# A change to a kernel

A Trainium2 kernel in raw Bass. Each change is traced through the code before it is run; then its result is given, and at the end why.

## The inputs

From the reference program:

~~~python
D_MODEL = 2048
BATCH = 1
SEQ = 256
DEPTH = 2
DEC_BATCH = 8
DEC_SEQ = 8
PAST_LEN = 256
PAGE_SIZE = 128
N_A_LAYERS = DEPTH // 2
N_B_LAYERS = DEPTH - N_A_LAYERS
POOL_WINDOWS = (2, 4, 8, 16)
N_POOL_GROUPS = len(POOL_WINDOWS)
POOL_GROUP_DIM = D_MODEL // N_POOL_GROUPS
POOL_BUF = max(POOL_WINDOWS) - 1
HEAD_DIM = 128
N_HEADS = D_MODEL // HEAD_DIM
N_KV_HEADS = 4
GQA_GROUP = N_HEADS // N_KV_HEADS
N_BRANCH = 3
CMP_BLOCK = 32
CMP_STRIDE = 16
CMP_HIDDEN = HEAD_DIM
SLC_BLOCK = 64
N_SELECT = 16
WINDOW = 512
WIN_QBLOCK = 128
SEL_QBLOCK = 16
N_BUCKETS = 32
MAX_DISTANCE = 128
D_FF = -(-8 * D_MODEL // (3 * 256)) * 256
RMS_EPS = 1e-6
SEL_BIG = 1e3
NEG_INF = -1e30
kernel_name = 'yoco_pool_nsa_decoder_step'
_drawn_inputs = setup_inputs
def setup_inputs(seed: int = 0) -> dict:
    key = jax.random.key(seed)
    ks = jax.random.split(key, 24)
    f32 = jnp.float32
    n_pages = PAST_LEN // PAGE_SIZE
    n_phys = -(-5 * DEC_BATCH * n_pages // 4)
    win_buf = min(WINDOW, PAST_LEN)
    qcols = N_HEADS * HEAD_DIM + N_BRANCH * N_HEADS
    kvcols = N_BRANCH * 2 * N_KV_HEADS * HEAD_DIM
    def nrm(k, shape, scale=1.0):
        return scale * jax.random.normal(k, shape, f32)
    perm = jax.random.permutation(ks[6], n_phys)
    page_table = perm[:DEC_BATCH * n_pages].reshape(DEC_BATCH, n_pages).astype(jnp.int32)
    return {
        'x_prompt': nrm(ks[0], (BATCH, SEQ, D_MODEL)),
        'x_sample': nrm(ks[1], (DEC_BATCH, DEC_SEQ, D_MODEL)),
        'state_pool': nrm(ks[2], (N_A_LAYERS, DEC_BATCH, POOL_BUF, D_MODEL)),
        'cache_cmp_kv': nrm(ks[3], (n_phys, PAGE_SIZE, 2, N_KV_HEADS, HEAD_DIM)),
        'cache_slc_kv': nrm(ks[4], (n_phys, PAGE_SIZE, 2, N_KV_HEADS, HEAD_DIM)),
        'state_win_kv': nrm(ks[5], (DEC_BATCH, win_buf, 2, N_KV_HEADS, HEAD_DIM)),
        'page_table': page_table,
        'norms': 1.0 + nrm(ks[7], (DEPTH, 4, D_MODEL), 0.05),
        'w_pool': nrm(ks[8], (N_A_LAYERS, N_POOL_GROUPS, POOL_GROUP_DIM, POOL_GROUP_DIM), POOL_GROUP_DIM ** -0.5),
        'pool_scale': 1.0 + nrm(ks[9], (N_A_LAYERS, D_MODEL), 0.1),
        'kv_norm': 1.0 + nrm(ks[10], (D_MODEL,), 0.05),
        'w_kv': nrm(ks[11], (D_MODEL, kvcols), D_MODEL ** -0.5),
        'cmp_pos': nrm(ks[12], (2, CMP_BLOCK, HEAD_DIM), 0.1),
        'cmp_w1': nrm(ks[13], (2, CMP_BLOCK, HEAD_DIM, CMP_HIDDEN), (CMP_BLOCK * HEAD_DIM) ** -0.5),
        'cmp_b1': nrm(ks[14], (2, CMP_HIDDEN), 0.01),
        'cmp_w2': nrm(ks[15], (2, CMP_HIDDEN, HEAD_DIM), CMP_HIDDEN ** -0.5),
        'w_q': nrm(ks[16], (N_B_LAYERS, D_MODEL, qcols), D_MODEL ** -0.5),
        'w_o': nrm(ks[17], (N_B_LAYERS, N_HEADS * HEAD_DIM, D_MODEL), (N_HEADS * HEAD_DIM) ** -0.5),
        'rel_bias': nrm(ks[18], (N_BUCKETS, N_HEADS), 0.2),
        'w_ffn_in': nrm(ks[19], (DEPTH, D_MODEL, 2 * D_FF), D_MODEL ** -0.5),
        'w_ffn_out': nrm(ks[20], (DEPTH, D_FF, D_MODEL), D_FF ** -0.5),
    }
def setup_inputs(seed=0):
    import zlib
    import numpy as np
    out = dict(_drawn_inputs(seed))
    spreads = {}
    factors = {'cmp_b1': 8.0}
    for name, (base, spread) in spreads.items():
        noise = np.random.default_rng([zlib.crc32(name.encode()), seed]).standard_normal(out[name].shape)
        drawn = base * np.exp(spread * noise) if base else spread * noise
        out[name] = __import__('jax').numpy.asarray(drawn.astype(out[name].dtype))
    for name, factor in factors.items():
        out[name] = (out[name] * factor).astype(out[name].dtype)
    return out
~~~

## The kernel

This version passes the check below. Parts that the changes do not touch are left out, as marked.

~~~python
from contextlib import ExitStack
import numpy as np
import concourse.bass as bass
from concourse import mybir
F32 = mybir.dt.float32
F32R = mybir.dt.float32r
I32 = mybir.dt.int32
ALU = mybir.AluOpType
ACT = mybir.ActivationFunctionType
AX = mybir.AxisListType
P = 128
D = 2048
KT = D // P
SEQ, DB, DS = 256, 8, 8
NS = DB * DS
NT = SEQ + NS
PAST = 256
PAGE = 128
NPG = PAST // PAGE
# ... lines 20 to 23 left out
BUF = 15
EXT_P = BUF + SEQ
EXT_B = BUF + DS
EXT = EXT_P + DB * EXT_B
NG = 4
GC = KT // NG
NH, NKV, HD = 16, 4, 128
# ... lines 31 to 33 left out
CB, CS = 32, 16
NCMP = (PAST - CB) // CS + 1
# ... lines 36 to 40 left out
NEW = NS
PW = KT * P
PO = HQ * P
P_POOL, P_FFN0 = 0, NG
# ... lines 45 to 47 left out
P_Q = P_KV + N_KVT
N_QT = NH + 1
P_WO = P_Q + N_QT
P_FFN1 = P_WO + KT
TOFF = KT - NG
C_ID, C_IM, C_HS, C_INV, C_RV = 0, 128, 192, 192 + 3 * 128, 192 + 3 * 128 + NG * NT
# ... lines 54 to 58 left out
    lo = (nc.sbuf_base + 31) // 32 * 32
# ... lines 60 to 65 left out
    def at(name, where, shape, dt=F32, off=None):
        n = int(np.prod(shape[1:])) * 4
        start = used.get(where, 0) if off is None else off
        used[where] = start + (n + 31) // 32 * 32
        return nc.alloc_sbuf_tensor_at(name, list(shape), dt, offset=region[where] + start)
    at.used = used
# ... lines 72 to 74 left out
NC4 = NKV * NCMP
SPANS_S = ((0, NC4), (64, SW_S), (64 + SW_S, SW_S))
def rep(ap, n):
    return ap.unsqueeze(1).broadcast_to([ap.shape[0], n, ap.shape[1]])
# ... lines 79 to 82 left out
def build(nc, x, st, gains, consts, onehot, rel, w_pool, w_in0, w_in1, w_out0, w_out1, w_kv, w_q, w_o, flips,
          cmp_data, cmp_w1, cmp_pos, cmp_b1, cmp_w2, slc_k, slc_kv, win_k, win_kv, pages,
          y_out, pool_p_out, pool_s_out, kv_out, win_out):
    at = plan_sbuf(nc)
# ... lines 87 to 91 left out
    ext = at("ext", "HID", [P, KT, EXT], off=0)
# ... lines 93 to 101 left out
    x_hi = at("x_hi", "X", [P, KT, NT], F32R)
    x_lo = at("x_lo", "X", [P, KT, NT], F32R)
    w_raw = at("w_raw", "RAW", [P, 2, PW])
    w_lo = at("w_lo", "LO", [P, 2, PW], F32R)
    w_hi = at("w_hi", "HI", [P, 2, PW], F32R)
    NP_ALL = DB * NPG
    rowsK = (at("rowsK0", "LO", [P, NP_ALL // 2, CS, 32], off=0), at("rowsK1", "RAW", [P, NP_ALL // 2, CS, 32], off=0))
    w1K = at("w1K", "Y", [P, CB, P], off=0)
# ... lines 110 to 112 left out
    w_rawX = at("w_rawX", "X", [P, PW], off=0)
    rowsV = at("rowsV", "HID", [P, NP_ALL, CS, 32], off=0)
    stS = at("stS", "X", [P, KT, DB, BUF], off=KT * NT * 4)
    w1V = at("w1V", "Z", [P, CB, P], off=0)
    sub1 = at("sub1", "Z", [P, DB * NKV, NSUB])
# ... lines 118 to 123 stand in the diff
    fold = at("fold", "X", [P, NSEQ], off=KT * NT * 4 + 2 * 2 * P * 4)
    rowsP = at("rowsP", "X", [P, 2, NKV * SEQ], off=KT * NT * 4 + (2 * 2 * P + NSEQ) * 4)
    vP = at("vP", "RAW", [P, 2, 2, NKV * HD], off=0)
    w_rawY = at("w_rawY", "Y", [P, PW], off=0)
    pastV = at("pastV", "LO", [P, 2, 2, NKV * HD], off=0)
# ... lines 129 to 134 left out
    cst = at("cst", "S", [P, C_INV])
    few = at("few", "S", [P, 8])
    rv, epsc, epsr, b1, b1e = few[:, 0:1], few[:, 1:2], few[:, 2:3], few[:, 3:5], few[:, 5:7]
    ones = at("ones", "S", [P, P])
# ... lines 139 to 141 left out
    acc = at("acc", "S", [P, NT], off=norm_at)
    r = at("r", "S", [P, NT])
    root = acc
    sq = at("sq", "S", [P, 2, NT])
# ... lines 146 to 153 left out
    hcS = at("hcS", "S", [P, 2, DB * NKV * NCMP])
    kcS = at("kcS", "S", [P, DB * NKV * NCMP])
    sub0 = at("sub0", "S", [P, DB * NKV, NSUB])
    hcP = at("hcP", "S", [P, 2, NKV * NCMP])
    tab = at("tab", "S", [NBUCK + 1, NH])
    shared_at = at.used["S"]
# ... lines 160 to 165 stand in the diff
    gT = at("gT", "S", [P, NT])
    gP = at("gP", "S", [P, 2, 3 * NH])
    vC = hcS[:, :, :].rearrange("p c n -> p (c n)")[:, 0:DB // 2 * HD].rearrange("p (n d) -> p n d", n=DB // 2)
    oN = at("oN", "S", [P, P])
    qS = at("qS", "S", [P, DB, NH, DS])
# ... lines 171 to 176 left out
    rootT, rT = rt[:, 0:3], rt[:, 3:6]
    ident = cst[:, C_ID:C_ID + P]
    row_dram = nc.dram_tensor("bias_by_distance", (NH, NL), F32, kind="Internal").ap()
    bias_dram = nc.dram_tensor("bias_rows", (NH, P, NL), F32, kind="Internal").ap()
    ps = nc.alloc_psum_tensor("ps", [P, 8, 512], F32)
    STAT = 7
    THIRDS = 0, P, NT - P
    def group_banks(c):
# ... lines 185 to 198 stand in the diff
    row_out = sem("row_out")
    bias_in, bias_s_in = sem("bias_in"), sem("bias_s_in")
    pastK_in, pastV_in = sem("pastK_in"), sem("pastV_in")
    states_out, rows_out, win_stored, y_stored = sem("states_out"), sem("rows_out"), sem("win_stored"), sem("y_stored")
# ... lines 203 to 209 stand in the diff
    yn_made, h_made, hacc_made, hg_made = sem("yn_made"), sem("h_made"), sem("hacc_made"), sem("hg_made")
    y_pool, y_dve = sem("y_pool"), sem("y_dve")
    xhi_made, x_made, x_used = sem("xhi_made"), sem("x_made"), sem("x_used")
# ... lines 213 to 219 stand in the diff
    rowsPV_made, rowsPK_made = sem("rowsPV_made"), sem("rowsPK_made")
    brow_sum, brow_made, b1_sum, b1_made = sem("brow_sum"), sem("brow_made"), sem("b1_sum"), sem("b1_made")
    hgx_made = sem("hgx_made")
    tab_made, trow_sum, trow_made, mask_set, bias_made = (
        sem(n) for n in ("tab_made", "trow_sum", "trow_made", "mask_set", "bias_made"))
    vt_sum, vt_made, vcp_made = sem("vt_sum"), sem("vt_made"), sem("vcp_made")
    vcs_sum, vcs_made = sem("vcs_sum"), sem("vcs_made")
    g_sum, sig_made, gates_made = sem("g_sum"), sem("sig_made"), sem("gates_made")
    s_made, s_read, max_made, exp_made, rec_made, p_made = (sem(n) for n in ("s_made", "s_read", "max_made",
                                                                             "exp_made", "rec_made", "p_made"))
    t_made, pTa_made, pTb_made, o_made, ohi_made, o_read = (sem(n) for n in ("t_made", "pTa_made", "pTb_made",
# ... lines 231 to 237 left out
    UNITS = NH + DB
    Q0, Q1 = CS, CS + P + CS
    ORDER = tuple(reversed(range(NG)))
# ... lines 241 to 250 left out
    def unit(p):
        b, k = divmod(p, 3)
        return NH + b if k == 1 else 2 * b + k // 2
    def place(u):
        return 3 * (u - NH) + 1 if u >= NH else 3 * (u // 2) + 2 * (u % 2)
    def c_rows(b):
        return slice(64 * (b % 2), 64 * (b % 2) + NC4)
    def is_sample(p):
        return 0 <= p < UNITS and unit(p) >= NH
    ext_s = ext[:, :, EXT_P:EXT].rearrange("p c (b j) -> p c b j", b=DB)
    KV_PARTS = (0, 3, 6, 8, 10, 12, 16, 20, 24)
# ... lines 262 to 269 left out
    def tiles_before(c, half):
        if isinstance(half, int):
            n = c + 2 * half
            return n * GC if n <= NG else n + TOFF
        return half * 2 + (c + TOFF)
    @block.sync
    def _(sp):
        def panel(c, half, src, width):
            slot = c % 2
# ... lines 279 to 287 left out
        def across(c, src, s):
            slot = (c + s) % 2
# ... lines 290 to 308 left out
        def page(p):
            return sp.value_load(pgs[0:1, p:p + 1], min_val=0, max_val=cmp_data.shape[1] - 1)
        sp.dma_start(pgs[:, :], pages[:, :]).then_inc(pages_in, 16)
        sp.dma_start(w1K[:, 0:CS, :], cmp_w1[0, :, 0:CS, :]).then_inc(w1K_in[0], 16)
        sp.wait_ge(pages_in, 16)
        half = NP_ALL // 2
        for p in range(half):
            if p == half // 2:
                sp.dma_start(w1K[:, CS:CB, :], cmp_w1[0, :, CS:CB, :]).then_inc(w1K_in[1], 16)
            sp.dma_start(rowsK[0][:, p, :, :], cmp_data[0, page(p)]).then_inc(cmpK_in[p // (half // 2)], 16)
# ... lines 319 to 334 stand in the diff
        sp.wait_ge(mix_made, NG)
        sp.dma_start(w1V[:, :, :], cmp_w1[1]).then_inc(w1V_in, 16)
        sp.wait_ge(mix_ready, NG)
# ... lines 338 to 392 left out
        for i in range(2, KT):
            panel(P_WO + i, 0, w_o[i], PW)
            if i < DB + 2:
                lo, hi = KV_PARTS[i - 2], KV_PARTS[i - 1]
# ... lines 397 to 408 left out
    def _(act):
        A = nc.scalar.activation
        def hi_split(c, half, width=PW, src=None):
            slot = c % 2
            src = w_raw[:, slot, 0:width] if src is None else src
            act.wait_ge(raw_in[slot], half * 16 + 16 * (c // 2 + 1))
            if not isinstance(half, int) or c + 2 * half >= 2:
                act.wait_ge(tile_made, tiles_before(c - 1, half))
            nc.scalar.copy(w_hi[:, slot, 0:width], src).then_inc(hi_made, 1)
        def tile_wait(c, half):
            act.wait_ge(tile_made, half * 2 + (c + TOFF + 1))
        def squares(m, src, ready, after=lambda i: None):
# ... lines 421 to 427 stand in the diff
            A(epsr[:, :], epsc[:, :], ACT.Sqrt)
        def rms_root(m):
            act.wait_ge(stat_made, m + 1)
            dst, src = (rootT, third_sum(m)[:, :, 0]) if m % 2 else (root[:, :], ps[:, STAT, 0:NT])
            A(dst, src, ACT.Sqrt, bias=epsc[:, 0:1], scale=1.0 / D).then_inc(root_made, 1)
# ... lines 433 to 440 left out
        def gelu(n, c, dst):
            act.wait_ge(cmp_pre, n + 1)
            act.wait_ge(b1_made, c + 1)
            A(dst.rearrange("p (a s) -> p a s", s=NCMP), sub0[:, 0:dst.shape[1] // NCMP, 0:NCMP],
              ACT.Gelu_apprx_tanh, bias=b1e[:, c:c + 1]).then_inc(cmp_hid, 1)
        def ffn(c, m, next_width, free=lambda: None, after=lambda: None):
# ... lines 447 to 489 left out
            def next_split(i):
                if i < KT - 2:
                    hi_split(o + i + 2, 0, PO)
                elif next_width and i == KT - 2:
# ... lines 494 to 501 stand in the diff
                x_high(k, g, i)
                A(y[:, i, :], h[:, i, :], ACT.Copy, scale=gn[:, g, i:i + 1]).then_inc(hg_made, 1)
                if i == 9:
                    hi_split(c + 2, 0)
                if i == 13:
                    hi_split(c + 3, 0)
            squares_pre(a, 0, 8)
            hi_split(c + 4, 0)
            squares_pre(a, 8, KT)
            hi_split(c + 5, 0)
            rms_root(m + 1)
# ... lines 513 to 518 stand in the diff
            for k in range(GC):
                i = ORDER[n] * GC + k
                dst = hg_front[:, (n - 1) * GC + k, :] if n else hg_back[:, k, :]
                A(dst, h[:, i, :], ACT.Copy, scale=gn[:, 0, i:i + 1]).then_inc(hgx_made, 1)
        def histories(lo, hi):
            nc.scalar.copy(ext_s[:, lo:hi, :, 0:BUF], stS[:, lo:hi, :, :]).then_inc(st_set, 1)
        for q in range(4):
            act.wait_ge(x_in[q], 16)
            nc.scalar.square(sq_all[:, q, :], h[:, q * GC:(q + 1) * GC, :].rearrange("p c t -> p (c t)")).then_inc(sqx_made, 1)
            if q == 3:
                act.dma_start(stS[:, :, :, :], st[:, :, :, :]).then_inc(st_in, 16)
# ... lines 530 to 536 stand in the diff
        def save_states(n):
            c = slice(ORDER[n] * GC, (ORDER[n] + 1) * GC)
            act.wait_ge(ext_made, n + 1)
            nc.scalar.copy(stP[:, c, :], ext[:, c, SEQ:EXT_P])
            nc.scalar.copy(stS[:, c, :, :], ext_s[:, c, :, DS:EXT_B]).then_inc(ext_saved, 1)
# ... lines 542 to 546 left out
        def feature(t):
            return ORDER[t // GC] * GC + t % GC
        def pool_tile(t):
# ... lines 550 to 561 stand in the diff
        act.wait_ge(st_set, 1)
        save_states(0)
# ... lines 564 to 566 left out
        act.wait_ge(st_set, 2)
        save_states(1)
# ... lines 569 to 575 stand in the diff
            pool_tile(t)
        act.wait_ge(lo_made, 2)
# ... lines 578 to 585 left out
        act.wait_ge(pages_in, 16)
        act.wait_ge(mix_ready, NG)
        act.wait_ge(states_out, 32)
        for t in range(2 * GC, 3 * GC):
            pool_tile(t)
# ... lines 591 to 603 stand in the diff
        act.wait_ge(vcs_sum, 1)
        for n in range(2):
            last = nc.scalar.copy(vC[c_rows(n), :, :], ps[c_rows(n), 5, :].rearrange("p (n d) -> p n d", d=HD))
# ... lines 607 to 654 left out
        def out_high(p):
            u, bank = unit(p), 6 + p % 2
# ... lines 657 to 663 left out
        def page(p):
            return act.value_load(pgs[0:1, p:p + 1], min_val=0, max_val=slc_kv.shape[0] - 1)
        def out_rows(p):
            act.wait_ge(o_made, p + 1)
            nc.scalar.copy(oN[:, :], ps[:, 6 + p % 2, 0:P]).then_inc(oN_made, 1)
            b = unit(p) - NH + 1
            if b < DB:
                act.wait_ge(o_made, place(NH + b - 1) + 1)
# ... lines 672 to 693 stand in the diff
        squares(5, y, lambda i: act.wait_ge(bank_read[(P_WO + i) % 2], (P_WO + i + TOFF) // 2 + 1),
                lambda i: hi_split(P_WO + i + 2, 0) if i < KT - 1 else None)
        post_and_pre(2, 5, 3, 6, P_FFN1)
# ... lines 697 to 699 left out
    def _(dve):
        V = nc.vector
        chain = [0]
        def link(ins):
            chain[0] += 1
            ins.then_inc(dve_chain, 1)
            dve.wait_ge(dve_chain, chain[0])
        def lo_split(c, half, width=PW, src=None):
            slot = c % 2
            src = w_raw[:, slot, 0:width] if src is None else src
            dve.wait_ge(hi_made, half * 2 + (c + 1))
            V.tensor_tensor(w_lo[:, slot, 0:width], src,
                            w_hi[:, slot, 0:width].bitcast(F32), ALU.subtract).then_inc(lo_made, 1)
        def tile_wait(c, half):
            dve.wait_ge(tile_made, half * 2 + (c + TOFF + 1))
        def rms_recip(m):
            dve.wait_ge(root_made, m + 1)
            if m % 2:
                V.reciprocal(rT, rootT).then_inc(r_made, 1)
                dve.wait_ge(rb_made, m // 2 + 1)
            else:
                V.reciprocal(r[:, :], root[:, :]).then_inc(r_made, 1)
                dve.wait_ge(r_made, m + 1)
        def x_low(k, g, i):
# ... lines 724 to 730 stand in the diff
            def add(i):
                dve.wait_ge(yn_made, 16 * a + i + 1)
# ... lines 733 to 738 stand in the diff
                    lo_split(c + 3, 0)
            rms_recip(m)
            for i in range(KT):
                if i > lag:
                    dve.wait_ge(h_made, KT * a + i - lag)
                V.scalar_tensor_tensor(out=t_add(i), in0=y[:, i, :], scalar=gn[:, g, i:i + 1],
                                       in1=r_post(c), op0=ALU.mult, op1=ALU.mult).then_inc(yn_made, 1)
                if i == 0 or i > lag:
                    add(max(i - lag, 0))
            if lag:
                add(KT - 1)
            for i in range(2, KT):
                if i == 8:
                    lo_split(c + 4, 0)
                dve.wait_ge(sq_made, 16 * m + i + 1)
                if i >= 4:
                    dve.wait_ge(hacc_made, (KT - 2) * a + i - 3)
                total = (acc, r)[i % 2][:, :]
                V.tensor_tensor(total, total, sq[:, i % 2, :], ALU.add).then_inc(hacc_made, 1)
            lo_split(c + 5, 0)
            rms_recip(m + 1)
        def last_norm(a, m, g):
# ... lines 761 to 763 left out
            def add(i):
# ... lines 765 to 784 left out
        link(V.tensor_tensor(sq_all[:, 1, :], sq_all[:, 0, :], sq_all[:, 3, :], ALU.add))
        link(V.tensor_tensor(sq_all[:, 3, 0:2 * NT], sq_all[:, 1, 0:2 * NT], sq_all[:, 1, 2 * NT:4 * NT], ALU.add))
        V.tensor_tensor(acc[:, :], sq_all[:, 3, 0:NT], sq_all[:, 3, NT:2 * NT], ALU.add).then_inc(x_sum, 1)
        def inputs(n):
# ... lines 789 to 796 stand in the diff
        def mix_low(n):
            g = ORDER[n]
# ... lines 799 to 804 left out
        def sample_means(n):
            g = ORDER[n]
            w = 2 ** (g + 1)
            src, bufs = ext_s[:, g * GC:(g + 1) * GC, :, :], (winA, winB)
# ... lines 809 to 813 left out
            for m in range(g + 1):
                d, dst = 2 ** m, bufs[m % 2][:, :, :].rearrange("p c (b j) -> p c b j", b=DB)
                lo = BUF - (w - 2 * d)
                link(V.tensor_tensor(dst[:, :, :, lo:EXT_B], src[:, :, :, lo:EXT_B], src[:, :, :, lo - d:EXT_B - d], ALU.add))
                src = dst
# ... lines 819 to 823 left out
        def prompt_means(n, between=lambda m: None):
# ... lines 825 to 827 left out
            bufs, lo = (postA, postB), BUF
# ... lines 829 to 835 left out
            for m in range(1, g + 1):
                d, src, dst = 2 ** m, bufs[1 - m % 2], bufs[m % 2]
# ... lines 838 to 844 left out
        def cmp_join(n, bank, nseq, pages_apart):
# ... lines 846 to 859 left out
            V.tensor_tensor(sub0[:, 0:nseq, 0:NCMP], sub0[:, 0:nseq, 0:NCMP], s1[:, 0:nseq, 1:NSUB],
                            ALU.add).then_inc(cmp_pre, 1)
        def bias_rows(c, bank):
            dve.wait_ge(brow_sum, c + 1)
            V.tensor_copy(brow[:, :], ps[:, bank, 0:P]).then_inc(brow_made, 1)
        def split_between(m):
# ... lines 866 to 896 stand in the diff
        dve.wait_ge(b1_sum, 1)
        bias_rows(1, 0)
# ... lines 899 to 907 stand in the diff
                n = pairs_before(c, q19, i)
                tile_wait(c, half)
                V.tensor_tensor(sg[:, :], ps[:, banks[0], 0:NT], r[:, :], ALU.mult).then_inc(bank_read[c % 2], 1)
# ... lines 911 to 965 left out
        def scaled(c, half, dst, bank=None):
# ... lines 967 to 1050 left out
        def scores_s(p):
            b, s3, a = unit(p) - NH, p % 3, 2 * (p % 2)
            W = PAST + NEW
# ... lines 1054 to 1080 left out
        def copy_p(p):
# ... lines 1082 to 1084 left out
            if is_sample(p):
                V.tensor_copy(pT[:, p % 2, 512:640], ps[:, 5, 0:P])
                rows = c_rows(unit(p) - NH)
# ... lines 1088 to 1091 left out
        def out_low(p):
            u, bank = unit(p), 6 + p % 2
# ... lines 1094 to 1125 left out
    def _(pool):
        G = nc.gpsimd
        def add_squares(m):
            pool.wait_ge(r_made, m)
# ... lines 1130 to 1136 stand in the diff
                pool.wait_ge(hg_made, KT * a + i + 1)
                pool.wait_ge(xhi_made, KT * k + i + 1)
                G.tensor_tensor(x_lo[:, i, :], y[:, i, :], x_hi[:, i, :].bitcast(F32), ALU.subtract).then_inc(x_made, 1)
        def clear_y(a, k):
            pool.wait_ge(x_made, KT * (k + 1))
            G.memset(y[:, :, :], 0.0).then_inc(y_zero, 1)
        def ffn(m):
# ... lines 1144 to 1148 left out
            with pool.Fori(0, NQ) as q:
# ... lines 1150 to 1152 left out
                pool.dma_start(win_out[b], win_kv[b, DS:PAST].rearrange("t c n -> t (c n)")).then_inc(win_stored, 16)
            a_pairs[0] += HT
            if m == 3:
                pool.wait_ge(cmp_pre, 2)
                pool.dma_start(oh[:, :], onehot[:, :]).then_inc(oh_in, 16)
            add_squares(m)
# ... lines 1159 to 1171 stand in the diff
        x_lows(1, 1)
        pool.wait_ge(trow_made, 1)
        pool.dma_start(row_dram[:, :], trow[:, 0:NL]).then_inc(row_out, 16)
        pool.wait_ge(row_out, 16)
        for n in range(NH // 2):
            pool.wait_ge(tile_made, P_KV + TOFF + 8 + 2 * n)
# ... lines 1178 to 1190 left out
        for p in range(UNITS):
# ... lines 1192 to 1201 left out
            else:
                W = PAST + NEW
# ... lines 1204 to 1216 left out
    def _(pe):
        M = nc.tensor.matmul
        T = nc.tensor.transpose
        def tile(c, half, kt, xh, xl, ready=None, used=None):
            slot = c % 2
            if half is None:
                pe.wait_ge(lo_made, c + 1)
            else:
                pe.wait_ge(lo_made, half * 2 + (c + 1))
                pe.wait_ge(bank_read[slot], half + (c + TOFF) // 2)
            out = ps[:, slot, 0:NT]
            for k in range(kt):
                if ready:
                    ready(k)
                wh, wl = w_hi[:, slot, k * P:(k + 1) * P], w_lo[:, slot, k * P:(k + 1) * P]
                M(out, wh, xh[:, k, :], start=(k == 0), stop=False)
                M(out, wh, xl[:, k, :], start=False, stop=False)
                last = M(out, wl, xh[:, k, :], start=False, stop=(k == kt - 1))
                if used and k < kt - 1:
                    last.then_inc(used, 1)
            last.then_inc(tile_made, 1)
# ... lines 1238 to 1240 left out
        def group(c, k):
            out = [ps[:, b, 0:NT] for b in group_banks(c)]
            for s in range(GC):
                slot = (c + s) % 2
# ... lines 1245 to 1258 left out
        def after_group(c, m, at_step=4, before=lambda: None):
            def sums(k):
                if k == at_step:
                    before()
                    pre_sum(m)
            tile(c + 4, None, KT, x_hi, x_lo, sums)
# ... lines 1265 to 1287 stand in the diff
            M(ps[:, STAT, 0:NT], ones[:, :], r[:, :], start=False, stop=True).then_inc(stat_made, 1)
        def x_ready(k):
            return lambda i: pe.wait_ge(x_made, 16 * k + i + 1)
# ... lines 1291 to 1311 left out
        def compress(bank, w1, rows, half, j):
            w = NP_ALL * 16
            return M(ps[:, bank + j // CS, half * w:(half + 1) * w], w1[:, j, :], rows[:, :, j % CS, :],
                     start=(j % CS == 0), stop=(j % CS == CS - 1))
# ... lines 1316 to 1321 left out
        def turn_bias(bank, c):
            pe.wait_ge(brow_made, c + 1)
            M(ps[:, bank, P:P + 1], brow[:, :], ones[:, 0:1], start=True, stop=True).then_inc(b1_sum, 1)
# ... lines 1325 to 1331 stand in the diff
        stay_warm(16)
        pe.wait_ge(w1K_in[0], 16)
        pe.wait_ge(cmpK_in[0], 16 * (NP_ALL // 4))
        keys(0, 0, CS)
        pe.wait_ge(w1K_in[1], 16)
        keys(0, CS, CB)
        pe.wait_ge(cmpK_in[1], 16 * (NP_ALL // 4))
# ... lines 1339 to 1352 stand in the diff
            pe.wait_ge(lo_made, s + 1)
            pe.wait_ge(mix_ready, s + 1)
# ... lines 1355 to 1366 left out
        pe.wait_ge(bank_read[0], KT // 2)
        pos_bias(0, 1, w1V)
        def values(half, lo, hi):
            n = NP_ALL // 2
            pe.wait_ge(cmpV_in[half], 16 * n)
# ... lines 1372 to 1387 stand in the diff
        across_rows(3, P_KV)
        pe.wait_ge(cmp_hid, 2)
        for b in range(DB):
            last = M(ps[c_rows(b), 5, b // 2 * HD:(b // 2 + 1) * HD], hcS[:, 1, b * NC4:(b + 1) * NC4], w2[:, 1, :],
# ... lines 1392 to 1411 left out
        def crow_part(c, w1, lo, hi):
            halves = w1[:, :, :].rearrange("p (a j) f -> p a j f", a=2)
            for j in range(lo, hi):
                for n in range(2):
                    o, q = n * NKV * SEQ // 2 + j, 64 * (j % 2) + 32 * n
                    rows = rowsP[:, c, o:o + NKV * SEQ // 2 - CS + 1:CS]
# ... lines 1418 to 1426 left out
        def turn_values(n):
            br, t = n // 2, n % 2
            for v in range(NKV):
                src = kv_tile((br + 1) * 2 * NKV + NKV + v)[:, t * P:(t + 1) * P]
# ... lines 1431 to 1444 left out
        for br in range(NBR):
# ... lines 1446 to 1462 left out
        def new_values():
            pe.wait_ge(vt_made, 2)
            for br in range(2):
                for v in range(NKV):
                    src = kv_tile((br + 1) * 2 * NKV + NKV + v)[:, SEQ:NT]
                    last = M(ps[br * NS:(br + 1) * NS, 5, v * HD:(v + 1) * HD], src, ident, start=True, stop=True)
            last.then_inc(vt_sum, 1)
        def kT(br, v):
            return kv_tile((br + 1) * 2 * NKV + v)
        def scores(p):
# ... lines 1473 to 1475 left out
            if u < NH:
# ... lines 1477 to 1481 left out
                M(ps[:, a + 1, Q1:Q1 + SEQ], q1, kT(1, v)[:, 0:SEQ], start=True, stop=True).then_inc(s_made, 1)
                return
            b = u - NH
            if b == 0:
                pe.wait_ge(qS_made, 1)
# ... lines 1487 to 1492 stand in the diff
                    M(ps[rows, a + br, 0:PAST], q, pastK[:, br, v, :], start=True, stop=True)
# ... lines 1494 to 1502 stand in the diff
                pe.wait_ge(pTa_made, p)
                pe.wait_ge(pTb_made, p)
            o = sc[:, p % 3, :]
            if not is_sample(p):
# ... lines 1507 to 1513 left out
            W = PAST + NEW
            for br in range(2):
                for t in range(2):
                    n = br * 2 + t
                    lo = 64 + br * (W + NEW) + t * P
# ... lines 1519 to 1524 left out
        def outputs(p):
            u, bank = unit(p), 6 + p % 2
            pe.wait_ge(pTa_made, p + 1)
            pe.wait_ge(pTb_made, p + 1)
            if p >= 2:
                pe.wait_ge(o_read, p - 1)
            t = pT[:, p % 2, :]
            if u < NH:
                v = slice((u // GQ) * HD, (u // GQ + 1) * HD)
                O = ps[:, bank, 0:SEQ]
                M(O, vP[:, 0, 0, v], t[:, 0:256], start=True, stop=False)
                M(O, vP[:, 1, 0, v], t[:, 256:512], start=False, stop=False)
                M(O, vCP[:, v], t[:, 768:1024], start=False, stop=False)
                M(O[:, P:SEQ], vP[:, 0, 1, v], t[:, 512:640], start=False, stop=False)
                M(O[:, P:SEQ], vP[:, 1, 1, v], t[:, 640:768], start=False, stop=True).then_inc(o_made, 1)
                return
            b = u - NH
            pe.wait_ge(pastV_in, 48 * (b + 1))
            if b == 0:
                pe.wait_ge(vcs_made, 1)
            def head(n):
                return slice(n * HD, (n + 1) * HD), ps[32 * n:32 * n + 32, bank, 0:HD]
            for br in range(2):
                for k in range(2):
                    for n in range(NKV):
                        v, O = head(n)
                        c0 = (br * 2 + k) * P + 32 * n
                        M(O, t[:, c0:c0 + 32], pastV[:, br, k, v], start=(br == 0 and k == 0), stop=False)
            for n in range(NKV):
                v, O = head(n)
                M(O, t[:, 512 + 32 * n:544 + 32 * n], vN[:, v], start=False, stop=False)
            M(ps[:, bank, 0:HD], t[c_rows(b), 768:896], vC[c_rows(b), b // 2, :], start=False, stop=True).then_inc(o_made, 1)
        def turn_outputs(p):
            pe.wait_ge(oN_made, unit(p) - NH + 1)
            T(ps[:, 6 + p % 2, P:2 * P], oN[:, :], ident).then_inc(oN_sum, 1)
        for s in range(UNITS + 4):
# ... lines 1561 to 1564 left out
            if s == 1:
                new_values()
# ... lines 1567 to 1580 stand in the diff
        stay_warm(1)
        across_rows(5, P_FFN1)
# ... lines 1583 to 1601 left out
    for br in range(NBR):
# ... lines 1603 to 1630 left out
    consts, hot, flip = shape_constants()
# ... lines 1632 to 1675 left out
~~~

## The check

Each version is built for the chip and then run in the instruction-level simulator with its race detector on. The run must end, and the outputs must be finite and agree with the reference within bounds. A version can fail by a data race, a semaphore race, a deadlock, NaN or inf, wrong values, a read of memory that it has not written, or a refusal by the build. The simulator fills memory that was never written with NaN and refuses most reads of bytes that still belong to an earlier tile.

## Change 1, to the kernel above

~~~diff
--- before.py
+++ after.py
@@ -118,6 +118,7 @@
     brow = at("brow", "Z", [P, P])
     winA = at("winA", "Z", [P, GC, DB * EXT_B], off=0)
     winB = at("winB", "Z", [P, GC, DB * EXT_B])
+    sq_wide = at("sq_wide", "X", [P, 2 * KT * NT], off=0)
     w1Kp = at("w1Kp", "RAW", [P, CB, P], off=0)
     w1Vp = at("w1Vp", "Z", [P, CB, P], off=0)
     crow = at("crow", "X", [P, 2, 2 * P], off=KT * NT * 4)
@@ -160,6 +161,7 @@
     postA = at("postA", "S", [P, GC, BUF + SEQ])
     postB = at("postB", "S", [P, GC, BUF + SEQ])
     inv = at("inv", "S", [P, NG, CS])
+    w_rawS = at("w_rawS", "S", [P, PW], off=shared_at)
     at.used["S"] = shared_at
     vCP = at("vCP", "S", [P, NKV * HD])
     biasC = at("biasC", "S", [P, 2, NH, NCMP])
@@ -185,14 +187,18 @@
         return 1 - c % 2, 2, 3, 4
     def third_sum(m):
         return ps[:, STAT - 2:STAT + 1, 0:1] if m > 1 else ps[:, STAT, 0:3].unsqueeze(2)
+    rx = ps[:, 5, 0:NT]
+    def sq_group(n):
+        lo = (KT + ORDER[n] * GC) * NT
+        return sq_wide[:, lo:lo + GC * NT].rearrange("p (c t) -> p c t", c=GC)
     def r_post(c):
         return ps[:, c % 2, 0:NT]
     sem = nc.alloc_semaphore
     x_in, const_in, st_in = [sem("x_in%d" % n) for n in range(4)], sem("const_in"), sem("st_in")
     cmp_half = sem("cmp_half")
     inv_in, w1K_in, sqx_made, x_sum = sem("inv_in"), [sem("w1K_in0"), sem("w1K_in1")], sem("sqx_made"), sem("x_sum")
-    gain_in, pos_in = sem("gain_in"), sem("pos_in")
-    pages_in, cmpK_in = sem("pages_in"), [sem("cmpK_in0"), sem("cmpK_in1"), sem("cmpK_in2")]
+    gain_in, pos_in, ident_in = sem("gain_in"), sem("pos_in"), sem("ident_in")
+    pages_in, cmpK_in = sem("pages_in"), [sem("cmpK_in%d" % n) for n in range(4)]
     w1V_in, cmpV_in = sem("w1V_in"), [sem("cmpV_in0"), sem("cmpV_in1")]
     raw_in = [sem("raw_in0"), sem("raw_in1")]
     w1Vp_in, w1Kp_in, oh_in, trow_out = sem("w1Vp_in"), sem("w1Kp_in"), sem("oh_in"), sem("trow_out")
@@ -203,7 +209,7 @@
     hi_made, lo_made, tile_made = sem("hi_made"), sem("lo_made"), sem("tile_made")
     bank_read = [sem("bank_read0"), sem("bank_read1")]
     hid_hi_made, hid_made, y_zero = sem("hid_hi_made"), sem("hid_made"), sem("y_zero")
-    set_made, acc_made = sem("set_made"), sem("acc_made")
+    set_made, acc_made, acc_sum_made = sem("set_made"), sem("acc_made"), sem("acc_sum_made")
     sq_made, stat_made, root_made, r_made = (sem(n) for n in ("sq_made", "stat_made",
                                                                        "root_made", "r_made"))
     rb_made = sem("rb_made")
@@ -213,7 +219,7 @@
     silu_made, sgr_made = sem("silu_made"), sem("sgr_made")
     st_set, ext_made, ext_saved = sem("st_set"), sem("ext_made"), sem("ext_saved")
     mix_made, mixhi_made, mix_ready = sem("mix_made"), sem("mixhi_made"), sem("mix_ready")
-    inputs_made, pooled = sem("inputs_made"), sem("pooled")
+    pooled, pad_set, rx_made = sem("pooled"), sem("pad_set"), sem("rx_made")
     cmp_sum, cmp_pre, cmp_hid, kc_sum, kc_made = (sem(n) for n in ("cmp_sum", "cmp_pre", "cmp_hid", "kc_sum",
                                                                    "kc_made"))
     crow_sum, crow_made, fold_made = sem("crow_sum"), sem("crow_made"), sem("fold_made")
@@ -319,16 +325,14 @@
         for i in range(4):
             sp.dma_start(h[:, i * GC:(i + 1) * GC, :], x[:, i * GC:(i + 1) * GC, :]).then_inc(x_in[i], 16)
         for p in range(half):
-            sp.dma_start(rowsK[1][:, p, :, :], cmp_data[0, page(half + p)]).then_inc(cmpK_in[2], 16)
+            sp.dma_start(rowsK[1][:, p, :, :], cmp_data[0, page(half + p)]).then_inc(cmpK_in[2 + p // (half // 2)], 16)
+        sp.dma_start(w_rawS[:, :], w_pool[ORDER[1]]).then_inc(raw_in[1], 16)
         sp.wait_ge(stat_made, 1)
         sp.dma_start(w_rawX[:, :], w_pool[ORDER[0]]).then_inc(raw_in[0], 16)
-        sp.dma_start(cst[:, :], consts[:, 0:C_INV]).then_inc(const_in, 16)
         sp.dma_start(rv[:, :], consts[:, C_RV:C_RV + 1], allow_slow_non_contiguous=True).then_inc(const_in, 16)
         sp.dma_start(b1[:, :], cmp_b1[:, :]).then_inc(const_in, 16)
         sp.dma_start(w2[:, :, :], cmp_w2[:, :, :]).then_inc(const_in, 16)
         sp.dma_start(tab[0:NBUCK, :], rel[:, :]).then_inc(const_in, 16)
-        sp.wait_ge(lo_made, 1)
-        sp.dma_start(w_rawX[:, :], w_pool[ORDER[1]]).then_inc(raw_in[1], 16)
         sp.wait_ge(cmp_sum, 1)
         panel(2, 0, w_pool[ORDER[2]], PW)
         panel(3, 0, w_pool[ORDER[3]], PW)
@@ -421,7 +425,7 @@
             for i in range(KT):
                 ready(i)
                 if i >= 2:
-                    act.wait_ge(acc_made, KT * (m // 2) + i)
+                    act.wait_ge(acc_made, KT * (m // 2 - 1) + i)
                 nc.scalar.square(sq[:, i % 2, :], src[:, i, :]).then_inc(sq_made, 1)
                 after(i)
         def sqrt_table():
@@ -494,8 +498,12 @@
                     hi_split(o + i + 2, 0, next_width)
             sqrt_table()
             squares(m, y, lambda i: act.wait_ge(bank_read[(o + i) % 2], (o + i + TOFF) // 2 + 1), next_split)
-        def post_and_pre(a, m, k, g, c):
+        def first_hidden():
+            gelu(0, 0, hcS[:, 0, :])
+            sqrt_table()
+        def post_and_pre(a, m, k, g, c, behind_root=lambda: None):
             rms_root(m)
+            behind_root()
             hi_split(c + 1, 0)
             for i in range(KT):
                 act.wait_ge(h_made, KT * a + i + 1)
@@ -513,6 +521,7 @@
         act.dma_start(gn[:, :, :], gains[:, :, :]).then_inc(gain_in, 16)
         act.dma_start(inv[:, :, :], consts[:, C_INV:C_RV].rearrange("p (g t) -> p g t", g=NG)[:, :, 0:CS]).then_inc(inv_in, 16)
         act.dma_start(pos[:, :, :], cmp_pos[:, :, :]).then_inc(pos_in, 16)
+        act.dma_start(cst[:, :], consts[:, 0:C_INV]).then_inc(ident_in, 16)
         act.wait_ge(set_made, 1)
         sqrt_table()
         def gained(n):
@@ -530,7 +539,8 @@
         act.wait_ge(gain_in, 16)
         gained(0)
         gained(1)
-        rms_root(0)
+        act.wait_ge(stat_made, 1)
+        A(rootT, ps[:, STAT, 0:3], ACT.Sqrt, bias=epsc[:, 0:1], scale=1.0 / D).then_inc(root_made, 1)
         gained(2)
         act.wait_ge(st_in, 16)
         histories(3 * GC, KT)
@@ -550,12 +560,12 @@
             act.wait_ge(tile_made, t + 1)
             n = feature(t)
             A(y[:, n, :], ps[:, t % 2, 0:NT], ACT.Copy, scale=gn[:, G_POOL, n:n + 1]).then_inc(bank_read[t % 2], 1)
-        def square_y(t):
-            act.wait_ge(pooled, t // GC + 1)
-            act.wait_ge(bank_read[t % 2], t // 2 + 1)
-            if t >= 2:
-                act.wait_ge(acc_made, t)
-            nc.scalar.square(sq[:, t % 2, :], y[:, feature(t), :]).then_inc(sq_made, 1)
+        def squares_y(n):
+            act.wait_ge(pooled, n + 1)
+            for b_ in range(2):
+                act.wait_ge(bank_read[b_], (n + 1) * GC // 2)
+            c = slice(ORDER[n] * GC, (ORDER[n] + 1) * GC)
+            nc.scalar.square(sq_group(n), y[:, c, :]).then_inc(sq_made, GC)
         def past_values(p):
             at_page = act.value_load(pgs[0:1, p:p + 1], min_val=0, max_val=cmp_data.shape[1] - 1)
             act.dma_start(rowsV[:, p, :, :], cmp_data[1, at_page]).then_inc(cmpV_in[0], 16)
@@ -569,7 +579,7 @@
         save_states(2)
         hi_split(0, 0, src=w_rawX[:, :])
         save_states(3)
-        hi_split(1, 0, src=w_rawX[:, :])
+        hi_split(1, 0, src=w_rawS[:, :])
         pool_tile(0)
         mix_high(1)
         for t in range(1, GC):
@@ -591,13 +601,12 @@
             past_values(2 * (t - 2 * GC) + 1)
         for n in range(GC):
             pool_tile(3 * GC + n)
-            square_y(n)
-        for t in range(GC, KT):
-            square_y(t)
+            if n == 1:
+                squares_y(0)
+        for n in range(1, NG):
+            squares_y(n)
         hi_split(P_FFN0, 0)
-        gelu(0, 0, hcS[:, 0, :])
-        sqrt_table()
-        post_and_pre(0, 1, 0, 2, P_FFN0)
+        post_and_pre(0, 1, 0, 2, P_FFN0, first_hidden)
         ffn(P_FFN0, 3, PW, after=lambda: gelu(1, 1, hcS[:, 1, :]))
         post_and_pre(1, 3, 1, G_KV, P_KV)
         hi_split(P_KV + 6, 0)
@@ -672,22 +681,32 @@
                 for n in range(NPG):
                     act.dma_start(pastV[:, 0, n, :], slc_kv[page(b * NPG + n), :, 1, :]).then_inc(pastV_in, 16)
                 act.dma_start(pastV[:, 1, :, :], win_kv[b, :, 1, :].rearrange("(t p) n -> p t n", p=P)).then_inc(pastV_in, 16)
+        def hi_half(n):
+            slot, part = P_WO % 2, slice(n * PW // 2, (n + 1) * PW // 2)
+            if n == 0:
+                act.wait_ge(raw_in[slot], 16 * (P_WO // 2 + 1))
+                act.wait_ge(tile_made, tiles_before(P_WO - 1, 0))
+                act.wait_ge(s_read, place(NH // 2 - 1) + 1)
+            last = nc.scalar.copy(w_hi[:, slot, part], w_raw[:, slot, part])
+            if n:
+                last.then_inc(hi_made, 1)
         for s in range(UNITS + 4):
             if s >= 4:
                 out_high(s - 4)
+            if s == UNITS + 1:
+                out_rows(s - 3)
             if 2 <= s < UNITS + 2:
                 copy_p(s - 2)
             if s < UNITS:
                 exps(s)
+            if s in (UNITS - 3, UNITS - 2):
+                hi_half(s - (UNITS - 3))
             if s == 0:
                 act.wait_ge(vt_sum, 5)
                 nc.scalar.copy(vN[:, :], ps[:, 5, :]).then_inc(vt_made, 1)
-            if is_sample(s - 3):
+            if s <= UNITS and is_sample(s - 3):
                 out_rows(s - 3)
-            if s == UNITS:
-                act.wait_ge(s_read, place(NH // 2 - 1) + 1)
-                hi_split(P_WO, 0)
-            if s == UNITS + 1:
+            if s == UNITS + 2:
                 act.wait_ge(s_read, UNITS)
                 hi_split(P_WO + 1, 0, src=w_rawY[:, :])
         sqrt_table()
@@ -724,7 +743,7 @@
             dve.wait_ge(xhi_made, 16 * k + i + 1)
             V.scalar_tensor_tensor(out=x_lo[:, i, :], in0=h[:, i, :], scalar=gn[:, g, i:i + 1],
                                    in1=x_hi[:, i, :].bitcast(F32), op0=ALU.mult, op1=ALU.subtract).then_inc(x_made, 1)
-        def post_norm(a, m, g, c):
+        def post_norm(a, m, g, c, at_seven=lambda: None):
             lag = 0 if c == P_FFN0 else 1
             def t_add(i):
                 return ps[:, STAT - i % 2 * lag, 0:NT]
@@ -733,6 +752,8 @@
                 V.tensor_tensor(h[:, i, :], h[:, i, :], t_add(i), ALU.add).then_inc(h_made, 1)
                 if i == 2:
                     lo_split(c + 1, 0)
+                if i == 7:
+                    at_seven()
                 if i == 11:
                     lo_split(c + 2, 0)
                 if i == 15:
@@ -789,8 +810,8 @@
             c = slice(ORDER[n] * GC, (ORDER[n] + 1) * GC)
             src = hg_front[:, (n - 1) * GC:n * GC, :] if n else hg_back
             dve.wait_ge(hgx_made, (n + 1) * GC)
-            V.tensor_tensor(ext[:, c, BUF:EXT_P], src[:, :, 0:SEQ], rep(r[:, 0:SEQ], GC), ALU.mult)
-            rs = rep(r[:, SEQ:NT], GC).rearrange("p c (b j) -> p c b j", b=DB)
+            V.tensor_tensor(ext[:, c, BUF:EXT_P], src[:, :, 0:SEQ], rep(rx[:, 0:SEQ], GC), ALU.mult)
+            rs = rep(rx[:, SEQ:NT], GC).rearrange("p c (b j) -> p c b j", b=DB)
             V.tensor_tensor(ext_s[:, c, :, BUF:EXT_B], src[:, :, SEQ:NT].rearrange("p c (b j) -> p c b j", b=DB), rs,
                             ALU.mult).then_inc(ext_made, 1)
             dve.wait_ge(ext_made, n + 1)
@@ -866,31 +887,43 @@
             if m == 0:
                 lo_split(3, 0)
         bias_rows(0, 4)
-        rms_recip(0)
+        dve.wait_ge(root_made, 1)
+        V.reciprocal(rT, rootT).then_inc(r_made, 1)
+        dve.wait_ge(rx_made, 1)
         inputs(0)
         sample_means(0)
         inputs(1)
         inputs(2)
         mix_low(0)
-        inputs(3)
         dve.wait_ge(cmp_half, 1)
         lo_split(0, 0, src=w_rawX[:, :])
+        inputs(3)
         sample_means(1)
         mix_low(1)
-        lo_split(1, 0, src=w_rawX[:, :])
+        lo_split(1, 0, src=w_rawS[:, :])
         sample_means(2)
         mix_low(2)
         sample_means(3)
         lo_split(2, 0)
         mix_low(3)
+        dve.wait_ge(pad_set, 1)
         prompt_means(0, split_between)
         for n in range(1, NG):
             prompt_means(n)
+        dve.wait_ge(sq_made, 2 * GC)
+        link(V.tensor_tensor(sq_group(1), sq_group(0), sq_group(1), ALU.add))
+        dve.wait_ge(sq_made, 3 * GC)
+        link(V.tensor_tensor(sq_group(2), sq_group(1), sq_group(2), ALU.add))
+        dve.wait_ge(sq_made, 4 * GC)
+        link(V.tensor_tensor(sq_group(3), sq_group(2), sq_group(3), ALU.add))
+        two = sq_group(3)
+        link(V.tensor_tensor(two[:, 0:2, :], two[:, 0:2, :], two[:, 2:4, :], ALU.add))
+        V.tensor_tensor(acc[:, :], two[:, 0, :], two[:, 1, :], ALU.add).then_inc(acc_sum_made, 1)
         def hidden_bias(c, col):
             dve.wait_ge(b1_sum, c + 1)
             V.scalar_tensor_tensor(out=b1e[:, c:c + 1], in0=col, scalar=1.0 / 32, in1=b1[:, c:c + 1], op0=ALU.mult,
                                    op1=ALU.add).then_inc(b1_made, 1)
-        dve.wait_ge(const_in, 16 * 5)
+        dve.wait_ge(const_in, 16 * 4)
         hidden_bias(0, ps[:, 4, P:P + 1])
         cmp_join(0, 2, DB * NKV, True)
         dve.wait_ge(brow_made, 1)
@@ -899,9 +932,10 @@
         lo_split(P_FFN0, 0)
         hidden_bias(1, ps[:, 0, P:P + 1])
         dve.wait_ge(b1_made, 2)
-        dve.wait_ge(kc_sum, 1)
-        V.tensor_copy(kcS[:, :], ps[:, 2, 0:DB * NKV * NCMP]).then_inc(kc_made, 1)
-        post_norm(0, 1, 1, P_FFN0)
+        def copy_kcS():
+            dve.wait_ge(kc_sum, 1)
+            V.tensor_copy(kcS[:, :], ps[:, 2, 0:DB * NKV * NCMP]).then_inc(kc_made, 1)
+        post_norm(0, 1, 1, P_FFN0, copy_kcS)
         def ffn(c, next_width, after=lambda: None):
             def pair(q19, i, w, banks=(c % 2, (c + 1) % 2), first=True, second=True):
                 half = q19 + i
@@ -1130,7 +1164,7 @@
             G.memset(acc[:, :], 0.0).then_inc(acc_made, 1)
             for i in range(KT - 1):
                 pool.wait_ge(sq_made, 16 * (m - 1) + i + 1)
-                pool.wait_ge(acc_made, KT * (m // 2) + i + 1)
+                pool.wait_ge(acc_made, KT * (m // 2 - 1) + i + 1)
                 G.tensor_tensor(acc[:, :], acc[:, :], sq[:, i % 2, :], ALU.add).then_inc(acc_made, 1)
         def x_lows(a, k):
             for i in range(KT):
@@ -1159,13 +1193,13 @@
         a_pairs = [0]
         G.memset(epsc[:, :], EPS).then_inc(hid_made, 1)
         G.memset(ones[:, :], 1.0)
-        G.memset(postA[:, :, 0:BUF], 0.0)
-        G.memset(postB[:, :, 0:BUF], 0.0)
         G.memset(ext[:, :, 0:BUF], 0.0).then_inc(set_made, 1)
         pool.wait_ge(ext_saved, NG)
         pool.dma_start(pool_p_out[:, :, :], stP[:, :, :]).then_inc(states_out, 16)
         pool.dma_start(pool_s_out[:, :, :, :], stS[:, :, :, :]).then_inc(states_out, 16)
-        add_squares(1)
+        pool.wait_ge(lo_made, 2)
+        G.memset(postA[:, :, 0:BUF], 0.0)
+        G.memset(postB[:, :, 0:BUF], 0.0).then_inc(pad_set, 1)
         x_lows(0, 0)
         clear_y(0, 0)
         ffn(3)
@@ -1265,23 +1299,23 @@
             pe.wait_ge(bank_read[c % 2], (c + 4 + TOFF) // 2 - 1)
             tile(c + 5, None, KT, x_hi, x_lo)
         def acc_sum(m):
-            pe.wait_ge(acc_made, KT * (m // 2 + 1))
-            for n, t in enumerate(THIRDS if m > 1 else ()):
+            pe.wait_ge(acc_made, KT * (m // 2))
+            for n, t in enumerate(THIRDS):
                 M(third_sum(m)[:, n], acc[:, t:t + P], ones[:, 0:1], start=True, stop=False)
             pe.wait_ge(sq_made, KT * m)
             for n, t in enumerate(THIRDS):
-                if m == 1:
-                    M(third_sum(m)[:, n], acc[:, t:t + P], ones[:, 0:1], start=True, stop=False)
                 last = M(third_sum(m)[:, n], sq[:, (KT - 1) % 2, t:t + P], ones[:, 0:1], start=False, stop=True)
             last.then_inc(stat_made, 1)
+        def spread_root(bank):
+            done = 0
+            for n, t in enumerate(THIRDS):
+                last = M(ps[:, bank, done:t + P], rT[:, n:n + 1].broadcast_to([P, P]), ident[:, done - t:P],
+                         start=True, stop=True)
+                done = t + P
+            return last
         def across_rows(m, c):
             pe.wait_ge(r_made, m + 1)
-            done = 0
-            for n, t in enumerate(THIRDS):
-                last = M(ps[:, c % 2, done:t + P], rT[:, n:n + 1].broadcast_to([P, P]), ident[:, done - t:P],
-                         start=True, stop=True)
-                done = t + P
-            last.then_inc(rb_made, 1)
+            spread_root(c % 2).then_inc(rb_made, 1)
         def pre_sum(m):
             pe.wait_ge(hacc_made, (KT - 2) * (m // 2))
             M(ps[:, STAT, 0:NT], ones[:, :], acc[:, :], start=True, stop=False)
@@ -1325,7 +1359,8 @@
         def keys(q, lo, hi):
             w, n = NP_ALL * 8, NP_ALL // 4
             for j in range(lo, hi):
-                last = M(ps[:, 2 + j // CS, q * w:(q + 1) * w], w1K[:, j, :], rowsK[0][:, q * n:(q + 1) * n, j % CS, :],
+                last = M(ps[:, 2 + j // CS, q * w:(q + 1) * w], w1K[:, j, :],
+                         rowsK[q // 2][:, (q % 2) * n:(q % 2 + 1) * n, j % CS, :],
                          start=(j % CS == 0), stop=(j % CS == CS - 1))
             return last
         pe.wait_ge(set_made, 1)
@@ -1339,14 +1374,20 @@
         keys(1, 0, CS)
         pe.wait_ge(pos_in, 16)
         pos_bias(4, 0, w1K)
-        keys(1, CS, CS + 4)
+        keys(1, CS, CB).then_inc(cmp_half, 1)
+        pe.wait_ge(cmpK_in[2], 16 * (NP_ALL // 4))
+        keys(2, 0, 4)
         pe.wait_ge(x_sum, 1)
-        M(ps[:, STAT, 0:NT], ones[:, :], acc[:, :], start=True, stop=True).then_inc(stat_made, 1)
-        keys(1, CS + 4, CB).then_inc(cmp_half, 1)
-        pe.wait_ge(cmpK_in[2], 16 * (NP_ALL // 2))
-        for j in range(CB):
-            last = compress(2, w1K, rowsK[1], 1, j)
-        last.then_inc(cmp_sum, 1)
+        for n, t in enumerate(THIRDS):
+            last = M(ps[:, STAT, n:n + 1], acc[:, t:t + P], ones[:, 0:1], start=True, stop=True)
+        last.then_inc(stat_made, 1)
+        keys(2, 4, 8)
+        pe.wait_ge(r_made, 1)
+        pe.wait_ge(ident_in, 16)
+        spread_root(5).then_inc(rx_made, 1)
+        keys(2, 8, CB)
+        pe.wait_ge(cmpK_in[3], 16 * (NP_ALL // 4))
+        keys(3, 0, CB).then_inc(cmp_sum, 1)
         turn_bias(4, 0)
         for s in range(NG):
             g = ORDER[s]
@@ -1372,16 +1413,21 @@
             for j in range(lo, hi):
                 last = compress(5, w1V, rowsV[:, half * n:(half + 1) * n, :, :], half, j)
             return last
-        values(0, 0, 24)
+        values(0, 0, 30)
         turn_bias(0, 1)
-        acc_sum(1)
-        values(0, 24, CB)
+        pe.wait_ge(acc_sum_made, 1)
+        for n, t in enumerate(THIRDS):
+            last = M(third_sum(1)[:, n], acc[:, t:t + P], ones[:, 0:1], start=True, stop=True)
+        last.then_inc(stat_made, 1)
+        values(0, 30, CB)
+        values(1, 0, 2)
+        pe.wait_ge(b1_made, 2)
+        across_rows(1, P_FFN0)
+        values(1, 2, 12)
         pe.wait_ge(cmp_hid, 1)
         M(ps[:, 2, 0:DB * NKV * NCMP], w2[:, 0, :], hcS[:, 0, :], start=True, stop=True).then_inc(kc_sum, 1)
-        values(1, 0, 4)
-        pe.wait_ge(b1_made, 2)
-        across_rows(1, P_FFN0)
-        values(1, 4, CB).then_inc(cmp_sum, 1)
+        values(1, 12, CB).then_inc(cmp_sum, 1)
+        pe.wait_ge(kc_made, 1)
         ffn(P_FFN0, 0, 2, 0)
         acc_sum(3)
         stay_warm(1)
@@ -1487,6 +1533,8 @@
             pe.wait_ge(pastK_in, 48 * (b + 1))
             def stacked(v):
                 return qS[:, b, v * GQ:(v + 1) * GQ, :].rearrange("p h i -> p (h i)"), slice(32 * v, 32 * v + 32)
+            M(ps[:, a, PAST + NEW:PAST + NEW + NC4], qS[:, b, :, :].rearrange("p h i -> p (h i)"),
+              kcS[:, b * NC4:(b + 1) * NC4], start=True, stop=True)
             for br in range(2):
                 for v in range(NKV):
                     q, rows = stacked(v)
@@ -1494,9 +1542,8 @@
             for br in range(2):
                 for v in range(NKV):
                     q, rows = stacked(v)
-                    M(ps[rows, a + br, PAST:PAST + NEW], q, kT(br, v)[:, SEQ:NT], start=True, stop=True)
-            M(ps[:, a, PAST + NEW:PAST + NEW + NC4], qS[:, b, :, :].rearrange("p h i -> p (h i)"),
-              kcS[:, b * NC4:(b + 1) * NC4], start=True, stop=True).then_inc(s_made, 1)
+                    last = M(ps[rows, a + br, PAST:PAST + NEW], q, kT(br, v)[:, SEQ:NT], start=True, stop=True)
+            last.then_inc(s_made, 1)
         def transposes(p):
             pe.wait_ge(p_made, p + 1)
             if p:
@@ -1567,14 +1614,22 @@
             if s == 2:
                 pe.wait_ge(vcp_made, 1)
                 pe.wait_ge(vt_made, 5)
-            if is_sample(s - 4):
+            if s >= UNITS and is_sample(s - 4):
+                turn_outputs(s - 4)
+            if 3 <= s < UNITS + 3:
+                outputs(s - 3)
+            if s < UNITS and is_sample(s - 4):
                 turn_outputs(s - 4)
             if 2 <= s < UNITS + 2:
                 transposes(s - 2)
-            if 3 <= s < UNITS + 3:
-                outputs(s - 3)
-        pe.wait_ge(o_read, UNITS)
-        with pe.Fori(0, KT // 2) as i:
+        def heads_ready(k):
+            if k == 0:
+                pe.wait_ge(o_read, UNITS - 1)
+            if k == unit(UNITS - 1):
+                pe.wait_ge(o_read, UNITS)
+        tile(P_WO, 0, KT, x_hi, x_lo, heads_ready)
+        tile(P_WO + 1, 0, KT, x_hi, x_lo)
+        with pe.Fori(1, KT // 2) as i:
             for j in range(2):
                 tile(P_WO + j, i, KT, x_hi, x_lo)
         acc_sum(5)
~~~

### Trace

1. Hunks in order.
- Layout: `sq_wide` at X offset 0; `w_rawS` at S offset `shared_at`, over postA/postB; `rx` = bank 5; `sq_group`.
- Semaphores: new `ident_in`, four `cmpK_in`, `acc_sum_made`, `pad_set`, `rx_made`; `inputs_made` gone.
- SP: keys pages split over `cmpK_in[2..3]`, `w_pool[ORDER[1]]` goes to `w_rawS` early, `cst` leaves, the `lo_made` 1 wait goes.
- ACT: `acc_made` offsets, `first_hidden`, `cst` DMA, root 0 into `rootT`, `squares_y`, `hi_half`, moved `out_rows` and `hi_split(P_WO + 1)`.
- DVE: `rx` inputs, moved `inputs(3)`, wide sums into acc, `const_in` 4, `copy_kcS` at i == 7.
- Pool: `add_squares(1)` gone, post memsets moved.
- PE: `acc_sum`, `spread_root`, keys by quarters, values reordered, scores reordered, `turn_outputs` after outputs, first two output tiles peeled.

2. `w_rawS`: does it hit live bytes? It spans 128*16*4 = 8192 bytes from `shared_at`. postA is 4*271*4 = 4336, padded to 4352; postB ends at 8688; inv begins at 8704. So inv, loaded at the start, is clear. The pads now follow `pool.wait_ge(lo_made, 2)`, which comes after `lo_split(1, 0, src=w_rawS)`, itself behind `hi_made`. DVE waits `pad_set` 1 before `prompt_means(0)`. Pool reaches there after `ext_saved` NG, which ACT gives after `inputs(3)`; no cycle.

3. raw_in: can panel 2 or 3 fill the count of the first loads? `raw_in[0]` gets w_rawX and then panel(2); the `lo_made` 1 wait between them is removed, and `cmp_sum` does not depend on hi_split(0). The body of `panel` is left out. In the old code the same question stood for `raw_in[1]` and panel(3) with only `cmp_sum` between, so its waits must lie in the unprinted lines if they exist. No printed line shows a fault; some doubt remains.

4. Keys: w = 128, q = 3 ends at column 512, so each bank is exactly filled. `rowsK[q // 2][:, (q % 2) * 4 ...]` takes four pages. Waits: 16*4 on `cmpK_in[2]` and `[3]`, each with four DMAs. In keys(2) the group opens in bank 2 at j = 0 and is interrupted after 4 and 8 only by writes to banks 7 and 5. No other start clears its bits. `cmp_half` still follows the last read of rowsK[0], guarding w_lo; `cmp_sum` follows rowsK[1].

5. Root 0: acc gives three columns of bank 7, then ACT sqrt to rootT, DVE reciprocal to rT, `r_made` 1, then PE into bank 5. Pieces: 0:128, 128:256, then t = 192, done = 256, `ident[:, 64:128]`; that maps columns 256..319 right. The ident DMA is waited by `ident_in` 16. rT is fp32 and each product has one nonzero, so the values hold. rootT and rT are next written after `stat_made` 2, well after `rx_made`.

6. Does anyone write bank 5 while DVE reads rx? PE afterwards writes banks 2, 3, 4 and pool banks 0/1; `values` writes 5 and 6, but only after the pool loop waited `mix_ready` up to 4 and `bank_read[0]` 8, both behind `inputs(3)`. One PSUM input per instruction, legal on DVE.

7. `inputs(3)` after `lo_split(0)`: DVE waits `hi_made` 1, and ACT issues hi_split(0) after `save_states(2)` (ext_made 3, already met) and before `save_states(3)`. No deadlock.

8. Wide squares. sq_group(n) occupies x_lo tiles of group ORDER[n]: 12..15 first, 0..3 last. stS covers the first 7680 bytes, tiles 0..5; ACT passed `states_out` 32 long before. Group n's PE reads are over since `bank_read` 2(n+1) on each bank means its tiles were evacuated. Where the mixes sit is left out; if they sit per group in x_lo, this closes. y is waited through `pooled` and bank_read. DVE waits 8, 12, 16 on sq_made, chain-linked, then acc. Total is 16, as before, so later `16 * (m - 1)` thresholds agree. The increment of 4 is unusual: the Trainium skill (Trainium Kernel Development and Optimization) says compute semaphores go by 1. A refusal would have to come from the builder, which no printed line shows.

9. acc_made now starts at 0: m = 3 gives 16, PE waits 16*(3//2) = 16; squares(3) waits i; m = 5: base 16, PE waits 32. Pool's `r_made` wait of 3 still holds with one increment each from root 0, 1 and 2. acc's last reader before DVE's new write finished before `stat_made` 1. Consistent.

10. Norm 1 order: PE turn_bias(0, 1) needs brow_made 2; DVE gets there after the acc sum, which needs only ACT squares. Then stat_made 2, ACT root, DVE reciprocal, across_rows into bank 0 after `b1_made` 2. DVE's i == 7 waits kc_sum; PE gives it after cmp_hid 1, from ACT's `first_hidden`, which needs cmp_pre 1 and b1_made 1, both earlier on DVE. PE's `kc_made` wait guards bank 2 before the FFN groups. DVE's t_add in bank 7 meets no PE write, as values use 5 and 6.

11. `const_in`: four DMAs remain (rv, b1, w2, tab), waited as 64. DVE has cst through rx_made. Unprinted waiters cannot be checked.

12. Attention tail. Each sample p is turned once: p = 1 at s = 5, p = 19 at s = 23, p = 22 at s = 26. outputs(s-3) before turn_outputs(s-4): it needs copies of s-3 (made at s-1) and o_read for s-5; neither needs the pending turn. ACT at s = 25 waits o_made 23, given by PE's outputs(22) before transposes(23), needing copies made at s = 24. At s = 26 PE turns 22 into bank 6 after oN_made 8, and outputs(23) uses bank 7. No cycle.

13. hi_half at s = 21, 22: `s_read` 12 (place(7) = 11), the same guard as before. Its raw load is unprinted. Were it held until the last pastK read at p = 22, PE could still reach scores(22), since transposes(19) and outputs(18) need only ACT's earlier work. The single increment after the second copy is in order on ACT's FIFO.

14. Peeled tiles: k = 0 waits o_read 23, covering p = 0..22; unit(23) = 15, so k = 15 waits 24. All other heads and all samples are complete. The tile writes bank 0 or 1, while p = 23 uses 2 and 3 for scores and 7 for outputs. Fori(1, 8) continues with halves 1..7; counts total 16 tiles.

15. Scores: the compressed matmul goes first into columns 320..379, the rest into other columns, none accumulating, so start clears nothing needed. `s_made` sits on the last one.

16. Weighing: no printed fault. The riskiest new access is `sq_group(n)` over x_lo, closed by the `bank_read` and `states_out` waits; the residual doubts are the unprinted `panel` waits after the dropped `lo_made` wait and the increment of four. The forecast is a pass.

Verdict before the run: it passes the check (chance of passing: 80 in 100).

### Result

The version passed the check. It also gave the right result on a Trainium2 chip.

## Why change 1 passed

A near version failed with a data race:

~~~text
RaceCondition: Single-core race (core 0)
WRITE(x_hi_61) without proper synchronization with prior op WRITE(w_rawX_72) that updates raw_in1 to 32, but this WRITE only waited on raw_in1 >= 16. The prior op is SDMA packets on HWDGE queue of SP (qSPDynamicHW) engines 0,1,2,3,4,5,6,7,8,9,10,11,12,13,14,15 (#29 on engine 0).
Prior Instruction I-373 :  SP DMACopy wait:S[lo_made]>=1 out=[dt.float32@w_rawX_72_set:[[2048, 128], [1, 2048]]] in=[dt.float32@w_pool_dram_set+262144:[[2048, 128], [1, 2048]]] queue=qSPDynamicHW mode=Copy oob_is_err=True cce_op=AluOpType.bypass single_packet=False ant_dge_precooked=True  update:S[raw_in1]+=16
[cut]
~~~

From that version to this one:

~~~diff
--- before.py
+++ after.py
@@ -334,6 +334,4 @@
         sp.dma_start(w2[:, :, :], cmp_w2[:, :, :]).then_inc(const_in, 16)
         sp.dma_start(tab[0:NBUCK, :], rel[:, :]).then_inc(const_in, 16)
-        sp.wait_ge(lo_made, 1)
-        sp.dma_start(w_rawX[:, :], w_pool[1]).then_inc(raw_in[1], 16)
         sp.wait_ge(cmp_sum, 1)
         panel(2, 0, w_pool[ORDER[2]], PW)
~~~

`w_rawX` and `x_hi` both start at offset 0 of region "X". `w_rawX` holds 2048 * 4 = 8192 bytes per partition, and an `x_hi` tile holds 320 * 4 = 1280, so the raw weights lie over tiles 0 to 6. The danger is a load of `w_rawX` that may still be landing when those `x_hi` tiles are written.

In this version only `w_pool[ORDER[0]]` goes there. `hi_split(0, 0, src=w_rawX[:, :])` waits for `raw_in[0]` at 16. The second matrix goes to `w_rawS`, and its `raw_in[1]` increment is the first 16 that `hi_split(1, 0, src=w_rawS[:, :])` waits for. `act.wait_ge(lo_made, 2)` puts both low splits before what ACT issues next.

The near version still had a second load of `w_rawX` behind `lo_made` 1, `sp.dma_start(w_rawX[:, :], w_pool[1])`; the kernel before the change loads `w_pool[ORDER[1]]` there, which is index 2. The message names that DMA, I-373: it brings `raw_in1` to 32, while the write of `x_hi_61` had waited only for 16, so nothing ordered the two. The cut message does not show the second instruction; it is likely the ACT write in `mix_high`, whose body is left out. Removing the load and its wait removes the pair.

The deciding rule, that an engine's write to bytes that an earlier DMA on SP's queue writes needs a wait covering that DMA, comes from the message. The DMA page of the Trainium skill agrees that only the full semaphore count means the data landed.

The trace in hindsight. The forecast was right. Step 2 placed `w_rawS` clear of inv and ordered it against the pads, and step 3 looked at the dropped `lo_made` wait. Neither said that `w_rawX` lies under `x_hi`, so the risk shown by the near version was closed only in part: the trace did not check that no second load of `w_rawX` remained.

Step 3 rested on the left-out body of `panel`, step 8 on the left-out placing of the mixes, step 11 on unprinted waiters and step 13 on an unprinted raw load. The pass settles those doubts for this build, and the builder accepted the increment of `GC` = 4 on `sq_made`. The correct chip result is one further run, not a proof of order.

To carry over. When a load moves to a new buffer, check that the old load of the old buffer is gone, and that every DMA into bytes shared with a later tensor is known complete, as by a wait for its full count, before that tensor is written.
